# A change to a kernel

A Trainium2 kernel in Tile. Each change is traced through the code before it is run; then its result is given, and at the end why.

## The inputs

From the reference program:

~~~python
D_MODEL = 1024
BATCH = 1
SEQ = 256
DEPTH = 2
N_MIXERS = 2
MEM_LEN = 256
HEAD_DIM = 64
MEM_HEADS = 4
MEM_WIDTH = MEM_HEADS * HEAD_DIM
TOK_WIDTH = D_MODEL - MEM_WIDTH
MOBA_HEADS = TOK_WIDTH // HEAD_DIM
MOBA_BLOCK = 256
MOBA_TOPK = 3
Q_CHUNK = 128
POOL_WINDOWS = (2, 4, 8, 16)
POOL_GROUPS = len(POOL_WINDOWS)
POOL_GROUP_WIDTH = TOK_WIDTH // POOL_GROUPS
D_FF = 4 * D_MODEL
ROPE_THETA = 10000.0
EPS = 1e-6
NEG = -1e30
N_POOL_LAYERS = (DEPTH + 1) // 2
N_MOBA_LAYERS = DEPTH // 2
kernel_name = "hybrid_pool_moba_memxattn_trunk"
_drawn_inputs = setup_inputs
def setup_inputs(seed: int = 0) -> dict:
    key = jax.random.key(seed)
    ks = jax.random.split(key, 20)
    f32 = jnp.float32
    def w(k, shape, fan_in):
        return jax.random.normal(k, shape, f32) * (fan_in ** -0.5)
    def gain(k, shape):
        return 1.0 + 0.1 * jax.random.normal(k, shape, f32)
    return {
        "x": jax.random.normal(ks[0], (BATCH, SEQ, D_MODEL), f32),
        "mem": jax.random.normal(ks[1], (BATCH, MEM_LEN, D_MODEL), f32),
        "g_mix": gain(ks[2], (DEPTH, D_MODEL)),
        "g_mem": gain(ks[3], (DEPTH, D_MODEL)),
        "g_mlp": gain(ks[4], (DEPTH, D_MODEL)),
        "w_in_pool": w(ks[5], (N_POOL_LAYERS, D_MODEL, TOK_WIDTH + MEM_WIDTH), D_MODEL),
        "w_pool_group": w(ks[6], (N_POOL_LAYERS, POOL_GROUPS, POOL_GROUP_WIDTH, POOL_GROUP_WIDTH), POOL_GROUP_WIDTH),
        "pool_scale": gain(ks[7], (N_POOL_LAYERS, TOK_WIDTH)),
        "w_in_moba": w(ks[8], (N_MOBA_LAYERS, D_MODEL, 3 * TOK_WIDTH + MEM_WIDTH), D_MODEL),
        "moba_q_gain": gain(ks[9], (N_MOBA_LAYERS, HEAD_DIM)),
        "moba_k_gain": gain(ks[10], (N_MOBA_LAYERS, HEAD_DIM)),
        "w_mem_kv": w(ks[11], (DEPTH, D_MODEL, 2 * MEM_WIDTH), D_MODEL),
        "mem_q_gain": gain(ks[12], (DEPTH, HEAD_DIM)),
        "mem_k_gain": gain(ks[13], (DEPTH, HEAD_DIM)),
        "w_out": w(ks[14], (DEPTH, TOK_WIDTH + MEM_WIDTH, D_MODEL), TOK_WIDTH + MEM_WIDTH),
        "w_ff1": w(ks[15], (DEPTH, D_MODEL, D_FF), D_MODEL),
        "w_ff2": w(ks[16], (DEPTH, D_FF, D_MODEL), D_FF),
    }
def setup_inputs(seed=0):
    import zlib
    import numpy as np
    out = dict(_drawn_inputs(seed))
    spreads = {}
    factors = {'g_mem': 7.018,
     'moba_q_gain': 6.211,
     'moba_k_gain': 6.181,
     'mem_q_gain': 8.0,
     'mem_k_gain': 8.0}
    for name, (base, spread) in spreads.items():
        noise = np.random.default_rng([zlib.crc32(name.encode()), seed]).standard_normal(out[name].shape)
        drawn = base * np.exp(spread * noise) if base else spread * noise
        out[name] = __import__('jax').numpy.asarray(drawn.astype(out[name].dtype))
    for name, factor in factors.items():
        out[name] = (out[name] * factor).astype(out[name].dtype)
    return out
~~~

## The kernel

This version passes the check below.

~~~python
from contextlib import ExitStack
import numpy as np
import concourse.bass as bass
import concourse.tile as tile
from concourse import mybir
from concourse._compat import with_exitstack
from concourse.masks import make_identity
F32 = mybir.dt.float32
F32R = mybir.dt.float32r
BF16 = mybir.dt.bfloat16
AF = mybir.ActivationFunctionType
ALU = mybir.AluOpType
AX = mybir.AxisListType
PSUM = bass.MemoryType.PSUM
P = 128
D = 1024
S = 256
HD = 64
TOK = 768
MEMW = 256
NKC = D // P
EPS = 1e-6
NEG = -1e30
WINDOWS = (2, 4, 8, 16)
GMIX, GMEM, GMLP = 0, 16, 32
PSC = 48
MQG, MKG = 54, 56
QG, KG = 58, 122
NSMALL = 186
POOL_PAIRS = [(ci, co) for co in range(6) for ci in range(6)
              if (ci * P) // 192 <= (co * P + P - 1) // 192
              and (co * P) // 192 <= (ci * P + P - 1) // 192
              and ((ci * P) // 192 in ((co * P) // 192, (co * P + P - 1) // 192)
                   or (ci * P + P - 1) // 192 in ((co * P) // 192, (co * P + P - 1) // 192))]
@with_exitstack
def trunk(ctx: ExitStack, tc: tile.TileContext, x, mem, small, bands, rope, mask,
          w_in_pool, w_pool_pad, w_in_moba, w_mem_kv, w_out, w_ff1, w_ff2, out):
    nc = tc.nc
    cp = ctx.enter_context(tc.tile_pool(name="cp", bufs=1))
    rawp = ctx.enter_context(tc.tile_pool(name="rawp", bufs=6))
    wp = ctx.enter_context(tc.tile_pool(name="wp", bufs=15))
    tp = ctx.enter_context(tc.tile_pool(name="tp", bufs=2))
    st = ctx.enter_context(tc.tile_pool(name="st", bufs=2))
    accp = ctx.enter_context(tc.tile_pool(name="accp", bufs=4, space=PSUM))
    psp = ctx.enter_context(tc.tile_pool(name="psp", bufs=4, space=PSUM))
    uid = [0]
    def nm(s):
        uid[0] += 1
        return f"{s}_{uid[0]}"
    def psum():
        return psp.tile([P, 512], F32, tag="ps", name=nm("ps"))
    def accum():
        return accp.tile([P, 512], F32, tag="acc", name=nm("acc"))
    xr = cp.tile([P, 2, D], F32, tag="xr", name="xr")
    x_v = x.rearrange("(b p) d -> p b d", p=P)
    for h in range(2):
        nc.sync.dma_start(xr[:, 0, h * 512:h * 512 + 512], x_v[:, 0, h * 512:h * 512 + 512])
    sm = cp.tile([P, NSMALL], F32, tag="sm", name="sm")
    nc.sync.dma_start(sm, small)
    ident = cp.tile([P, P], F32, tag="ident", name="ident")
    make_identity(nc, ident)
    mhalf = cp.tile([P, 16], F32, tag="mhalf", name="mhalf")
    nc.gpsimd.memset(mhalf, -0.5)
    def load_raw(src):
        n = src.shape[1]
        k = src.shape[0] // P
        r = rawp.tile([P, k, n], F32, tag="raw", name=nm("raw"))
        nc.sync.dma_start(r, src.rearrange("(k p) n -> p k n", p=P))
        return r
    def split(raw, g=None):
        n = raw.shape[-1]
        hi = wp.tile([P, n], F32R, tag="hi", name=nm("hi"))
        lo = wp.tile([P, n], F32R, tag="lo", name=nm("lo"))
        if g is None:
            nc.scalar.activation(hi, raw, AF.Copy)
            nc.vector.tensor_tensor(lo, raw, hi.bitcast(F32), op=ALU.subtract)
        else:
            nc.scalar.activation(hi, raw, AF.Copy, scale=g)
            nc.vector.scalar_tensor_tensor(lo, raw, g, hi.bitcast(F32), op0=ALU.mult, op1=ALU.subtract)
        return hi, lo
    def mm3(o, a, b, start, stop):
        nc.tensor.matmul(o, a[0], b[0], start=start, stop=False)
        nc.tensor.matmul(o, a[0], b[1], start=False, stop=False)
        nc.tensor.matmul(o, a[1], b[0], start=False, stop=stop)
    def evac_split(ps, hi, lo, g=None):
        if g is None:
            nc.scalar.activation(hi, ps, AF.Copy)
            nc.vector.tensor_tensor(lo, ps, hi.bitcast(F32), op=ALU.subtract)
        else:
            nc.scalar.activation(hi, ps, AF.Copy, scale=g)
            nc.vector.scalar_tensor_tensor(lo, ps, g, hi.bitcast(F32), op0=ALU.mult, op1=ALU.subtract)
    def transpose4(src, ncol, hi, lo):
        for c0 in range(0, ncol, 4):
            n = min(4, ncol - c0)
            ps = psum()
            for c in range(n):
                nc.tensor.transpose(ps[:, c * P:(c + 1) * P], src[:, (c0 + c) * P:(c0 + c + 1) * P], ident)
            v = ps[:, :n * P].rearrange("p (c t) -> p c t", c=n)
            evac_split(v, hi[:, c0:c0 + n, :], lo[:, c0:c0 + n, :])
    def big_t(name):
        return (tp.tile([P, NKC, S], F32R, tag="thi", name=nm(name)),
                tp.tile([P, NKC, S], F32R, tag="tlo", name=nm(name)))
    def norm_stats(src, name):
        junk = st.tile([P, D], BF16, tag="junk", name=nm("junk"), bufs=1)
        m = st.tile([P, 1], F32, tag="m_" + name, name=nm("m"))
        ms = st.tile([P, 1], F32, tag="ms_" + name, name=nm("ms"))
        nc.scalar.activation(junk, src, AF.Square, scale=1.0 / 32.0, accum_out=m)
        nc.vector.tensor_scalar_add(ms, m, EPS)
        return ms
    def rsqrt(src, name):
        n = src.shape[1]
        r = st.tile([P, n], F32, tag="r_" + name, name=nm("r"))
        nc.gpsimd.tensor_tensor(r, src, mhalf[:, :n], op=ALU.pow)
        return r
    def scaled(src, f, name):
        t = st.tile([P, 1], F32, tag="s_" + name, name=nm("s"))
        nc.vector.tensor_scalar_mul(t, src, f)
        return t
    def blk(t, b, c):
        return t[0][:, c, b * P:(b + 1) * P], t[1][:, c, b * P:(b + 1) * P]
    def head_r(z, nh, eps64, name):
        sq = st.tile([P, 512], F32, tag="sq", name=nm("sq"), bufs=1)
        nc.scalar.activation(sq[:, :nh * HD], z, AF.Square)
        ss = st.tile([P, nh], F32, tag="ss", name=nm("ss"))
        nc.vector.tensor_reduce(ss, sq[:, :nh * HD].rearrange("p (h d) -> p h d", d=HD), axis=AX.X, op=ALU.add)
        t = st.tile([P, nh], F32, tag="sst", name=nm("sst"))
        nc.vector.tensor_scalar_add(t, ss, eps64)
        return rsqrt(t, name)
    def heads(ap):
        return ap.rearrange("p (h d) -> p h d", d=HD)
    def bcast(r, nh):
        return r.unsqueeze(2).to_broadcast([P, nh, HD])
    def in_chunk(t, w, c0, gcol):
        a = [accum(), accum()]
        for q in range(4):
            raw = load_raw(w[q * 256:(q + 1) * 256, c0:c0 + 512])
            for j in range(2):
                k = 2 * q + j
                p = split(raw[:, j, :], sm[:, gcol + k:gcol + k + 1])
                for b in range(2):
                    mm3(a[b], blk(t, b, k), p, k == 0, k == NKC - 1)
        return a
    mkp = ctx.enter_context(tc.tile_pool(name="mkp", bufs=1))
    def mem_kv_mm(l):
        return in_chunk(memT, w_mem_kv[l], 0, GMEM + 8 * l)
    def mem_kv_finish(l, a, pool):
        hi = pool.tile([P, 2, S], F32R, tag="mkh", name=nm("mkh"))
        lo = pool.tile([P, 2, S], F32R, tag="mkl", name=nm("mkl"))
        v = pool.tile([P, 2, MEMW], F32, tag="mv", name=nm("mv"))
        ps = psum()
        for b in range(2):
            r = head_r(a[b][:, :MEMW], 4, mem_e64[b], f"mk{b}")
            kn = st.tile([P, MEMW], F32, tag="kn", name=nm("kn"))
            nc.vector.tensor_tensor(heads(kn), heads(a[b][:, :MEMW]), bcast(r, 4), op=ALU.mult)
            nc.scalar.activation(v[:, b, :], a[b][:, MEMW:], AF.Copy, scale=mem_r[b])
            for c in range(2):
                nc.tensor.transpose(ps[:, c * S + b * P:c * S + b * P + P], kn[:, c * P:(c + 1) * P], ident)
        evac_split(ps.rearrange("p (c t) -> p c t", c=2), hi, lo, mgain[l])
        return hi, lo, v
    def mem_q(a, b, e64, qT, name):
        q = st.tile([P, MEMW], F32, tag="mq", name=nm("mq"))
        nc.scalar.activation(q, a, AF.Copy)
        r = head_r(a, 4, e64, f"mq{b}")
        ps = psum()
        for c in range(2):
            nc.tensor.transpose(ps[:, c * P:(c + 1) * P], q[:, c * P:(c + 1) * P], ident)
        evac_split(ps[:, :2 * P].rearrange("p (c t) -> p c t", c=2),
                   qT[0][:, :, b * P:(b + 1) * P], qT[1][:, :, b * P:(b + 1) * P])
        return r
    def exp_t(pool, entries, p, nbuf):
        tot = sum(e[1] for e in entries)
        o = 0
        for src, n, sc, nb, sm_ in entries:
            nc.scalar.activation(p[:, o:o + n], src, AF.Exp, bias=nb, scale=sc, accum_out=sm_)
            o += n
        ps = psum()
        for c in range(tot // P):
            nc.tensor.transpose(ps[:, c * P:(c + 1) * P], p[:, c * P:(c + 1) * P], ident)
        pT = pool.tile([P, 512], F32, tag="pT", name=nm("pT"), bufs=nbuf)
        nc.scalar.activation(pT[:, :tot], ps[:, :tot], AF.Copy)
        return pT
    def mem_scores(b, j, mq, mk, a, sums, pool, nbuf):
        ps = psum()
        rr = slice(j * HD, j * HD + HD)
        for c in range(2):
            mm3(ps[:, c * S:(c + 1) * S],
                (mq[0][rr, c, b * P:(b + 1) * P], mq[1][rr, c, b * P:(b + 1) * P]),
                (mk[0][rr, c, :], mk[1][rr, c, :]), True, True)
        mx = st.tile([P, 2], F32, tag="mx", name=nm("mx"), bufs=4)
        nc.vector.tensor_reduce(mx, ps.rearrange("p (h n) -> p h n", h=2), axis=AX.X, op=ALU.max)
        nb = st.tile([P, 2], F32, tag="nb", name=nm("nb"), bufs=4)
        nc.vector.scalar_tensor_tensor(nb, mx, -1.0, a[:, j:j + 3:2], op0=ALU.mult, op1=ALU.mult)
        p = pool.tile([P, 512], F32, tag="s", name=nm("s"), bufs=nbuf[0])
        return exp_t(pool, [(ps[:, c * S:(c + 1) * S], S, a[:, 2 * c + j:2 * c + j + 1], nb[:, c:c + 1],
                             sums[:, 2 * c + j:2 * c + j + 1]) for c in range(2)], p, nbuf[1])
    def wout_rows(l, k, xacc, catT, gcol=None):
        raw = load_raw(w_out[l][k * P:(k + 1) * P, :])
        g = None if gcol is None else sm[:, gcol:gcol + 1]
        ps_ = [split(raw[:, 0, h * 512:(h + 1) * 512], g) for h in range(2)]
        return ps_
    def wout_phase(l, order, catT, gcol):
        a = [[accum(), accum()], [accum(), accum()]]
        tail = []
        for i, k in enumerate(order):
            pieces = wout_rows(l, k, a, catT, gcol + k if gcol is not None and k < 6 else None)
            if i < 4:
                for b in range(2):
                    for h in range(2):
                        mm3(a[b][h], blk(catT, b, k), pieces[h], i == 0, False)
            else:
                tail.append((k, pieces))
        for b in range(2):
            for i, (k, pieces) in enumerate(tail):
                for h in range(2):
                    mm3(a[b][h], blk(catT, b, k), pieces[h], False, i == 3)
            yield b, a[b]
    def after_mix(accs, t):
        e2 = []
        for b, a in accs:
            for h in range(2):
                nc.vector.tensor_tensor(xr[:, b, h * 512:(h + 1) * 512], a[h], xr[:, b, h * 512:(h + 1) * 512], op=ALU.add)
            transpose4(xr[:, b, :], NKC, t[0][:, :, b * P:(b + 1) * P], t[1][:, :, b * P:(b + 1) * P])
            ms = norm_stats(xr[:, b, :], f"mlp{b}")
            r2 = st.tile([P, 1], F32, tag=f"r2{b}", name=nm("r2"))
            nc.vector.reciprocal(r2, ms)
            e2.append(r2)
        return e2
    def mlp(l, t, r2, hp, finish):
        acc = [[accum(), accum()], [accum(), accum()]]
        def ff1(g):
            z = [psum(), psum()]
            pieces = []
            for q in range(4):
                raw = load_raw(w_ff1[l][q * 256:(q + 1) * 256, g * 512:(g + 1) * 512])
                for j in range(2):
                    k = 2 * q + j
                    pieces.append(split(raw[:, j, :], sm[:, GMLP + 8 * l + k:GMLP + 8 * l + k + 1]))
            for o, w in ((0, S),) if g else ((0, P), (P, P)):
                for n in range(4):
                    for k, pc in enumerate(pieces):
                        c = (n % 2) * S + o
                        mm3(z[n // 2][:, c:c + w], (pc[0][:, n * P:(n + 1) * P], pc[1][:, n * P:(n + 1) * P]),
                            (t[0][:, k, o:o + w], t[1][:, k, o:o + w]), k == 0, k == NKC - 1)
            res = []
            for i in range(2):
                r = hp.tile([P, 512], F32, tag="r", name=nm("r"), bufs=2)
                nc.scalar.activation(r, z[i], AF.Relu)
                hh = hp.tile([P, 512], F32R, tag="hh", name=nm("hh"), bufs=4)
                nc.scalar.activation(hh, r, AF.Square)
                h = hp.tile([P, 512], F32, tag="h", name=nm("h"), bufs=2)
                nc.vector.scalar_tensor_tensor(h, z[i], 0.0, r, op0=ALU.max, op1=ALU.mult)
                hl = hp.tile([P, 512], F32R, tag="hl", name=nm("hl"), bufs=4)
                nc.vector.tensor_tensor(hl, h, hh.bitcast(F32), op=ALU.subtract)
                res.append((hh, hl))
            return res
        def ff2(g, hs):
            last = g == 7
            held = []
            def go(b, f, pieces):
                hh, hl = hs[f // 2]
                o = (f % 2) * S + b * P
                for h in range(2):
                    mm3(acc[b][h], (hh[:, o:o + P], hl[:, o:o + P]), pieces[h], g == 0 and f == 0, last and f == 3)
            for f in range(4):
                raw = load_raw(w_ff2[l][g * 512 + f * P:g * 512 + (f + 1) * P, :])
                pieces = [split(raw[:, 0, h * 512:(h + 1) * 512]) for h in range(2)]
                go(0, f, pieces)
                if last:
                    held.append(pieces)
                else:
                    go(1, f, pieces)
            if last:
                finish(0, acc[0], r2)
                for f in range(4):
                    go(1, f, held[f])
                finish(1, acc[1], r2)
        prev = ff1(0)
        for g in range(1, 8):
            cur = ff1(g)
            ff2(g - 1, prev)
            prev = cur
        ff2(7, prev)
    xT = big_t("xT")
    x_ms, x_r, x_e64 = [None, None], [None, None], [None, None]
    def mix_stats(b):
        ms = norm_stats(xr[:, b, :], f"mix{b}")
        x_ms[b] = ms
        x_r[b] = rsqrt(ms, f"mix{b}")
        x_e64[b] = scaled(ms, 64.0 * EPS, f"mix{b}")
    transpose4(xr[:, 0, :], NKC, xT[0][:, :, 0:P], xT[1][:, :, 0:P])
    with tc.tile_pool(name="l0", bufs=1) as lp:
        memT = (lp.tile([P, NKC, S], F32R, tag="mth", name="mth"),
                lp.tile([P, NKC, S], F32R, tag="mtl", name="mtl"))
        bhi = lp.tile([P, 1152], F32R, tag="bhi", name="bhi")
        aB = [accum(), accum()]
        for q in range(4):
            raw = load_raw(w_in_pool[0][q * 256:(q + 1) * 256, 512:1024])
            if q == 0:
                nc.sync.dma_start(xr[:, 1, :], x_v[:, 1, :])
                transpose4(xr[:, 1, :], NKC, xT[0][:, :, P:S], xT[1][:, :, P:S])
            for j in range(2):
                k = 2 * q + j
                p = split(raw[:, j, :], sm[:, GMIX + k:GMIX + k + 1])
                for b in range(2):
                    mm3(aB[b], blk(xT, b, k), p, k == 0, k == NKC - 1)
        for b in range(2):
            mix_stats(b)
        mem_r, mem_e64 = [], []
        for b in range(2):
            raw = load_raw(mem[b * P:(b + 1) * P, :])
            ms = norm_stats(raw[:, 0, :], f"mem{b}")
            mem_r.append(rsqrt(ms, f"mem{b}"))
            mem_e64.append(scaled(ms, 64.0 * EPS, f"mem{b}"))
            transpose4(raw[:, 0, :], NKC, memT[0][:, :, b * P:(b + 1) * P], memT[1][:, :, b * P:(b + 1) * P])
        mgain = []
        for l in range(2):
            g = cp.tile([P, 1], F32, tag=f"mg{l}", name=f"mg{l}")
            nc.vector.scalar_tensor_tensor(g, sm[:, MQG + l:MQG + l + 1], 8.0, sm[:, MKG + l:MKG + l + 1],
                                           op0=ALU.mult, op1=ALU.mult)
            mgain.append(g)
        hhi = lp.tile([P, 2, TOK], F32R, tag="hhi", name="hhi")
        hlo = lp.tile([P, 2, TOK], F32R, tag="hlo", name="hlo")
        mq = (lp.tile([P, 2, S], F32R, tag="mqh", name="mqh0"), lp.tile([P, 2, S], F32R, tag="mql", name="mql0"))
        mqa = []
        for b in range(2):
            evac_split(aB[b][:, :256], hhi[:, b, 512:], hlo[:, b, 512:], x_r[b])
            mqa.append(mem_q(aB[b][:, 256:], b, x_e64[b], mq, f"{b}"))
        mk0 = mem_kv_finish(0, mem_kv_mm(0), lp)
        for i, n in enumerate((1024, 128)):
            raw = rawp.tile([P, n], F32, tag="raw", name=nm("raw"))
            nc.sync.dma_start(raw, bands[:, i * 1024:i * 1024 + n])
            nc.gpsimd.tensor_copy(bhi[:, i * 1024:i * 1024 + n], raw)
        cat = big_t("cat")
        def mem_out(b, pTs, v, sums):
            o = psum()
            for h in range(4):
                for kb in range(2):
                    nc.tensor.matmul(o[:, h * HD:(h + 1) * HD], pTs[h % 2][:, (h // 2) * S + kb * P:(h // 2) * S + kb * P + P],
                                     v[:, kb, h * HD:(h + 1) * HD], start=kb == 0, stop=kb == 1)
            inv = st.tile([P, 4], F32, tag="inv", name=nm("inv"))
            nc.vector.reciprocal(inv, sums)
            on = st.tile([P, MEMW], F32, tag="on", name=nm("on"))
            nc.vector.tensor_tensor(heads(on), heads(o[:, :MEMW]), bcast(inv, 4), op=ALU.mult)
            transpose4(on, 2, cat[0][:, 6:8, b * P:(b + 1) * P], cat[1][:, 6:8, b * P:(b + 1) * P])
        for b in range(2):
            sums = st.tile([P, 4], F32, tag="sums", name=nm("sums"))
            pTs = [mem_scores(b, h2, mq, mk0[:2], mqa[b], sums, lp, (2, 4)) for h2 in range(2)]
            mem_out(b, pTs, mk0[2], sums)
        dhi, dlo = big_t("d")
        def band_one(o, w, c):
            first = bhi[:, w * P:(w + 1) * P]
            gen = bhi[:, 512 + w * P:512 + (w + 1) * P]
            off = bhi[:, 1024 + w * 16:1024 + (w + 1) * 16]
            flo = bhi[:, 1088 + w * 16:1088 + (w + 1) * 16]
            cs = slice(c * P, (c + 1) * P)
            h0, l0, h1, l1 = hhi[:, 0, cs], hlo[:, 0, cs], hhi[:, 1, cs], hlo[:, 1, cs]
            nc.tensor.matmul(o[:, :P], h0, first, start=True, stop=False)
            nc.tensor.matmul(o[:, :P], l0, first, start=False, stop=False)
            nc.tensor.matmul(o[:, :16], h0, flo, start=False, stop=True)
            nc.tensor.matmul(o[:, P:S], h1, gen, start=True, stop=False)
            nc.tensor.matmul(o[:, P:S], l1, gen, start=False, stop=False)
            nc.tensor.matmul(o[:, P:P + 16], h0, off, start=False, stop=False)
            nc.tensor.matmul(o[:, P:P + 16], l0, off, start=False, stop=True)
        def band_chunk(c):
            w0, w1 = (c * P) // 192, (c * P + P - 1) // 192
            ps = psum()
            band_one(ps[:, :S], w0, c)
            if w1 == w0:
                evac_split(ps[:, :S], dhi[:, c, :], dlo[:, c, :])
            else:
                band_one(ps[:, S:], w1, c)
                for j in range(2):
                    rr = slice(j * HD, (j + 1) * HD)
                    evac_split(ps[rr, j * S:(j + 1) * S], dhi[rr, c, :], dlo[rr, c, :])
        wpool = {}
        for i in range(4):
            n = min(4, 14 - 4 * i)
            raw = rawp.tile([P, n * P], F32, tag="raw", name=nm("raw"))
            nc.sync.dma_start(raw, w_pool_pad[:, i * 512:i * 512 + n * P])
            wph, wpl = split(raw)
            for j in range(n):
                wpool[POOL_PAIRS[4 * i + j]] = (wph[:, j * P:(j + 1) * P], wpl[:, j * P:(j + 1) * P])
        def group_out(co):
            ps = psum()
            cis = [ci for ci, c in POOL_PAIRS if c == co]
            for i, ci in enumerate(cis):
                mm3(ps[:, :S], wpool[(ci, co)], (dhi[:, ci, :], dlo[:, ci, :]), i == 0, i == len(cis) - 1)
            evac_split(ps[:, :S], cat[0][:, co, :], cat[1][:, co, :])
        for c in (4, 5):
            band_chunk(c) if c != 4 else None
        aA = in_chunk(xT, w_in_pool[0], 0, GMIX)
        band_chunk(4)
        for b in range(2):
            evac_split(aA[b], hhi[:, b, :512], hlo[:, b, :512], x_r[b])
        group_out(5)
        for c in (3, 2, 1, 0):
            band_chunk(c)
        aM = mem_kv_mm(1)
        for co in (4, 3, 2, 1, 0):
            group_out(co)
        mk1 = mem_kv_finish(1, aM, mkp)
        x1T = big_t("x1T")
        r2 = after_mix(wout_phase(0, (6, 7, 5, 4, 3, 2, 1, 0), cat, PSC), x1T)
    x2T = None
    def finish0(b, a, r2):
        for h in range(2):
            s = xr[:, b, h * 512:(h + 1) * 512]
            nc.vector.scalar_tensor_tensor(s, a[h], r2[b], s, op0=ALU.mult, op1=ALU.add)
        transpose4(xr[:, b, :], NKC, x2T[0][:, :, b * P:(b + 1) * P], x2T[1][:, :, b * P:(b + 1) * P])
        mix_stats(b)
    x2T = big_t("x2T")
    with tc.tile_pool(name="m0", bufs=2) as hp:
        mlp(0, x1T, r2, hp, finish0)
    with tc.tile_pool(name="l1", bufs=1) as lp:
        rp = lp.tile([P, 2, 2, 32], F32, tag="rp", name="rp")
        nc.sync.dma_start(rp, rope)
        mk = lp.tile([P, S], F32, tag="mk", name="mk")
        nc.sync.dma_start(mk, mask)
        tcs = lp.tile([P, 2, 2, 2, HD], F32, tag="tcs", name="tcs")
        for i, (gc, f) in enumerate(((QG, 1.0), (KG, 8.0))):
            for b in range(2):
                cc, ss = rp[:, b, 0, :], rp[:, b, 1, :]
                g1, g2 = sm[:, gc:gc + 32], sm[:, gc + 32:gc + 64]
                for j, (g, src, sg) in enumerate(((g1, cc, f), (g2, cc, f), (g2, ss, -f), (g1, ss, f))):
                    nc.vector.scalar_tensor_tensor(tcs[:, i, b, j // 2, (j % 2) * 32:(j % 2) * 32 + 32],
                                                   g, sg, src, op0=ALU.mult, op1=ALU.mult)
        qT = (lp.tile([P, 6, S], F32R, tag="qh", name="qh"), lp.tile([P, 6, S], F32R, tag="ql", name="ql"))
        kT = (lp.tile([P, 6, S], F32R, tag="kh", name="kh"), lp.tile([P, 6, S], F32R, tag="kl", name="kl"))
        v = lp.tile([P, 2, TOK], F32, tag="v", name="v")
        qa = [lp.tile([P, 12], F32, tag=f"qa{b}", name=f"qa{b}") for b in range(2)]
        ka = [lp.tile([P, 12], F32, tag=f"ka{b}", name=f"ka{b}") for b in range(2)]
        def rope_part(z, b, which, nh, dst):
            t1 = lp.tile([P, 512], F32, tag="t1", name=nm("t1"))
            t2 = lp.tile([P, 512], F32, tag="t2", name=nm("t2"))
            n = nh * HD
            tb = tcs[:, which, b, 0, :].unsqueeze(1).to_broadcast([P, nh, HD])
            nc.vector.tensor_tensor(heads(t1[:, :n]), heads(z), tb, op=ALU.mult)
            for half in range(2):
                o = half * 32
                tb = tcs[:, which, b, 1, o:o + 32].unsqueeze(1).to_broadcast([P, nh, 32])
                nc.vector.tensor_tensor(heads(t2[:, :n])[:, :, o:o + 32], heads(z)[:, :, 32 - o:64 - o], tb, op=ALU.mult)
            nc.vector.tensor_tensor(dst, t1[:, :n], t2[:, :n], op=ALU.add)
        def qk_evac(a, b, parts):
            r = head_r(a, 8, x_e64[b], f"qk{b}")
            rot = lp.tile([P, 512], F32, tag="rot", name=nm("rot"), bufs=2)
            for which, c0, nh, h0 in parts:
                z = a[:, c0:c0 + nh * HD]
                dst = rot[:, c0:c0 + nh * HD]
                rope_part(z, b, which, nh, dst)
                if which:
                    nc.vector.tensor_tensor(heads(dst), heads(dst), bcast(r[:, c0 // HD:c0 // HD + nh], nh), op=ALU.mult)
                else:
                    nc.vector.tensor_copy(qa[b][:, h0:h0 + nh], r[:, c0 // HD:c0 // HD + nh])
            ps = psum()
            for c in range(4):
                nc.tensor.transpose(ps[:, c * P:(c + 1) * P], rot[:, c * P:(c + 1) * P], ident)
            pv = ps.rearrange("p (c t) -> p c t", c=4)
            for which, c0, nh, h0 in parts:
                T = kT if which else qT
                cc, n = c0 // P, nh // 2
                evac_split(pv[:, cc:cc + n, :], T[0][:, h0 // 2:h0 // 2 + n, b * P:(b + 1) * P],
                           T[1][:, h0 // 2:h0 // 2 + n, b * P:(b + 1) * P])
        sums = [lp.tile([P, 16], F32, tag=f"sums{b}", name=f"sums{b}") for b in range(2)]
        pTs = [{}, {}]
        def tok_scores(b, h0, nh):
            nk = P * (b + 1)
            ps = psum()
            s = lp.tile([P, 512], F32, tag="s", name=nm("s"), bufs=3)
            mx = st.tile([P, nh], F32, tag="mx", name=nm("mx"), bufs=4)
            for j in range(nh):
                h = h0 + 2 * j
                rr = slice((h % 2) * HD, (h % 2) * HD + HD)
                o = slice(j * nk, (j + 1) * nk)
                mm3(ps[:, o], (qT[0][rr, h // 2, b * P:(b + 1) * P], qT[1][rr, h // 2, b * P:(b + 1) * P]),
                    (kT[0][rr, h // 2, :nk], kT[1][rr, h // 2, :nk]), True, True)
            for j in range(nh):
                o = slice(j * nk, (j + 1) * nk)
                nc.vector.tensor_tensor_reduce(s[:, o], ps[:, o], mk[:, S - nk:], scale=1.0, scalar=-3.0e38,
                                               op0=ALU.add, op1=ALU.max, accum_out=mx[:, j:j + 1])
            nb = st.tile([P, nh], F32, tag="nb", name=nm("nb"), bufs=4)
            nc.vector.scalar_tensor_tensor(nb, mx, -1.0, qa[b][:, h0:h0 + 2 * nh - 1:2], op0=ALU.mult, op1=ALU.mult)
            pT = exp_t(lp, [(s[:, j * nk:(j + 1) * nk], nk, qa[b][:, h0 + 2 * j:h0 + 2 * j + 1], nb[:, j:j + 1],
                             sums[b][:, h0 + 2 * j:h0 + 2 * j + 1]) for j in range(nh)], s, 8)
            for j in range(nh):
                pTs[b][h0 + 2 * j] = [pT[:, j * nk + kb * P:j * nk + (kb + 1) * P] for kb in range(b + 1)]
        cat = big_t("cat")
        def av_out(b, c0, srcs):
            n = len(srcs)
            w = n * HD
            o = psum()
            for j, lst in enumerate(srcs):
                for i, (pT, vv) in enumerate(lst):
                    nc.tensor.matmul(o[:, j * HD:(j + 1) * HD], pT, vv, start=i == 0, stop=i == len(lst) - 1)
            inv = st.tile([P, 8], F32, tag="inv8", name=nm("inv"))
            nc.vector.reciprocal(inv[:, :n], sums[b][:, c0 // HD:c0 // HD + n])
            on = lp.tile([P, 512], F32, tag="rot", name=nm("on"), bufs=2)
            nc.vector.tensor_tensor(heads(on[:, :w]), heads(o[:, :w]), bcast(inv[:, :n], n), op=ALU.mult)
            transpose4(on, n // 2, cat[0][:, c0 // P:c0 // P + n // 2, b * P:(b + 1) * P],
                       cat[1][:, c0 // P:c0 // P + n // 2, b * P:(b + 1) * P])
        a = in_chunk(x2T, w_in_moba[0], 2048, GMIX + 8)
        mq = (lp.tile([P, 2, S], F32R, tag="pT", name="mqh1", bufs=8), lp.tile([P, 2, S], F32R, tag="pT", name="mql1", bufs=8))
        mqa = []
        for b in range(2):
            mqa.append(mem_q(a[b][:, 256:], b, x_e64[b], mq, f"{b}"))
            nc.scalar.activation(v[:, b, 512:], a[b][:, :256], AF.Copy, scale=x_r[b])
        def mem_part(b):
            mp = [mem_scores(b, h2, mq, mk1[:2], mqa[b], sums[b][:, 12:16], lp, (3, 8)) for h2 in range(2)]
            av_out(b, 768, [[(mp[h % 2][:, (h // 2) * S + kb * P:(h // 2) * S + (kb + 1) * P],
                              mk1[2][:, kb, h * HD:(h + 1) * HD]) for kb in range(2)] for h in range(4)])
        def tok_out(b, h0, nh):
            av_out(b, h0 * HD, [[(pTs[b][h][kb], v[:, kb, h * HD:(h + 1) * HD]) for kb in range(b + 1)]
                                for h in range(h0, h0 + nh)])
        chunks = ((0, [(0, 0, 8, 0)]), (512, [(0, 0, 4, 8), (1, 256, 4, 0)]), (1024, [(1, 0, 8, 4)]))
        for i, (c0, parts) in enumerate(chunks):
            a = in_chunk(x2T, w_in_moba[0], c0, GMIX + 8)
            for b in range(2):
                qk_evac(a[b], b, parts)
            if i == 0:
                for b in range(2):
                    mem_part(b)
        for b in range(2):
            for j in range(2):
                tok_scores(b, 8 + j, 2)
        for b in range(2):
            tok_out(b, 8, 4)
        for j in range(2):
            tok_scores(0, j, 4)
            tok_scores(1, j, 2)
            tok_scores(1, 4 + j, 2)
        a = in_chunk(x2T, w_in_moba[0], 1536, GMIX + 8)
        for b in range(2):
            nc.scalar.activation(v[:, b, :512], a[b], AF.Copy, scale=x_r[b])
        for b in range(2):
            tok_out(b, 0, 8)
        x3T = big_t("x3T")
        r2 = after_mix(wout_phase(1, (6, 7, 4, 5, 0, 1, 2, 3), cat, None), x3T)
    with tc.tile_pool(name="m1", bufs=2) as hp:
        def finish1(b, a, r2):
            for h in range(2):
                o = hp.tile([P, 512], F32, tag="o", name=nm("o"), bufs=2)
                nc.vector.scalar_tensor_tensor(o, a[h], r2[b], xr[:, b, h * 512:(h + 1) * 512], op0=ALU.mult, op1=ALU.add)
                nc.sync.dma_start(out[b * P:(b + 1) * P, h * 512:(h + 1) * 512], o)
        mlp(1, x3T, r2, hp, finish1)
def _bands():
    t = np.arange(S)
    first = np.zeros((P, 4, P)); gen = np.zeros((P, 4, P)); off = np.zeros((P, 4, 16)); flo = np.zeros((P, 4, 16))
    for i, w in enumerate(WINDOWS):
        m = ((t[:, None] <= t[None, :]) & (t[:, None] > t[None, :] - w)) / np.minimum(t + 1, w)[None, :] - np.eye(S)
        f = m[:P, :P].astype(np.float32)
        hi = (f.view(np.uint32) + np.uint32(0x800) & np.uint32(0xFFFFF000)).view(np.float32)
        first[:, i] = hi
        flo[:, i] = (m[:P, :P] - hi)[:, :16]
        gen[:, i] = m[P:, P:]
        off[:, i] = m[:P, P:P + 16]
    return np.concatenate([a.reshape(P, -1) for a in (first, gen, off, flo)], axis=1).astype(np.float32)
def _rope():
    pos = np.arange(S, dtype=np.float32)
    inv = np.float32(10000.0) ** (-np.arange(0, HD, 2, dtype=np.float32) / np.float32(HD))
    ang = pos[:, None] * inv[None, :].astype(np.float32)
    t = np.stack([np.cos(ang), np.sin(ang)], axis=1).astype(np.float32)
    return np.ascontiguousarray(t.reshape(2, P, 2, 32).transpose(1, 0, 2, 3))
def _mask():
    m = np.zeros((P, S), np.float32)
    m[:, P:] = np.where(np.arange(P)[None, :] <= np.arange(P)[:, None], 0.0, NEG)
    return m
def _small(i):
    s = np.zeros((P, NSMALL), np.float32)
    for c, n in ((GMIX, "g_mix"), (GMEM, "g_mem"), (GMLP, "g_mlp")):
        s[:, c:c + 16] = i[n].reshape(2 * NKC, P).T
    s[:, PSC:PSC + 6] = i["pool_scale"].reshape(6, P).T
    for c, n in ((MQG, "mem_q_gain"), (MKG, "mem_k_gain")):
        s[:64, c:c + 2] = i[n].T
        s[64:, c:c + 2] = i[n].T
    s[:, QG:QG + HD] = i["moba_q_gain"].reshape(1, HD)
    s[:, KG:KG + HD] = i["moba_k_gain"].reshape(1, HD)
    return s
def _pool_pad(w):
    full = np.zeros((TOK, TOK), np.float32)
    for g in range(4):
        full[g * 192:(g + 1) * 192, g * 192:(g + 1) * 192] = w[0, g]
    return np.concatenate([full[ci * P:(ci + 1) * P, co * P:(co + 1) * P] for ci, co in POOL_PAIRS], axis=1)
def kernel(**inputs):
    import concourse.bacc as _bacc
    from concourse.bass_utils import run_bass_kernel_spmd as _run
    i = {k: np.asarray(v) for k, v in inputs.items()}
    ins = {
        "x": i["x"].reshape(S, D), "mem": i["mem"].reshape(S, D), "small": _small(i), "bands": _bands(),
        "rope": _rope(), "mask": _mask(), "w_in_pool": i["w_in_pool"], "w_pool_pad": _pool_pad(i["w_pool_group"]),
        "w_in_moba": i["w_in_moba"], "w_mem_kv": i["w_mem_kv"], "w_out": i["w_out"],
        "w_ff1": i["w_ff1"], "w_ff2": i["w_ff2"],
    }
    nc = _bacc.Bacc("TRN2", target_bir_lowering=False, num_devices=1)
    arrays, args = {}, []
    for name, a in ins.items():
        a = np.ascontiguousarray(a)
        arrays[f"in_{name}_dram"] = a
        args.append(nc.dram_tensor(f"in_{name}_dram", a.shape, mybir.dt.from_np(a.dtype), kind="ExternalInput").ap())
    args.append(nc.dram_tensor("out_0_dram", (S, D), F32, kind="ExternalOutput").ap())
    with tile.TileContext(nc) as tc:
        trunk(tc, *args)
    r = _run(nc, [arrays], core_ids=[0])
    return r.results[0]["out_0_dram"].reshape(1, S, D)
~~~

## The check

Each version is built for the chip and then run in the instruction-level simulator with its race detector on. The run must end, and the outputs must be finite and agree with the reference within bounds. A version can fail by a data race, a semaphore race, a deadlock, NaN or inf, wrong values, a read of memory that it has not written, or a refusal by the build. The simulator fills memory that was never written with NaN and refuses most reads of bytes that still belong to an earlier tile. Tile gives a tile its slot at its first write; tiles of one tag take their slots in the order in which the code first writes them, while other ready work may be reordered; a deadlock over slots is found when the kernel is built.

## Change 1, to the kernel above

~~~diff
--- before.py
+++ after.py
@@ -130,10 +130,16 @@
         return ap.rearrange("p (h d) -> p h d", d=HD)
     def bcast(r, nh):
         return r.unsqueeze(2).to_broadcast([P, nh, HD])
-    def in_chunk(t, w, c0, gcol):
+    def in_chunk(t, w, c0, gcol, c1=None):
         a = [accum(), accum()]
         for q in range(4):
-            raw = load_raw(w[q * 256:(q + 1) * 256, c0:c0 + 512])
+            if c1 is None:
+                raw = load_raw(w[q * 256:(q + 1) * 256, c0:c0 + 512])
+            else:
+                raw = rawp.tile([P, 2, 512], F32, tag="raw", name=nm("raw"))
+                for i, c in enumerate((c0, c1)):
+                    nc.sync.dma_start(raw[:, :, i * 256:(i + 1) * 256],
+                                      w[q * 256:(q + 1) * 256, c:c + 256].rearrange("(k p) n -> p k n", p=P))
             for j in range(2):
                 k = 2 * q + j
                 p = split(raw[:, j, :], sm[:, gcol + k:gcol + k + 1])
@@ -210,71 +216,90 @@
             else:
                 tail.append((k, pieces))
         for b in range(2):
-            for i, (k, pieces) in enumerate(tail):
-                for h in range(2):
+            for h in range(2):
+                for i, (k, pieces) in enumerate(tail):
                     mm3(a[b][h], blk(catT, b, k), pieces[h], False, i == 3)
-            yield b, a[b]
+                yield b, h, a[b][h]
+    def residual_t(b, h, t):
+        transpose4(xr[:, b, h * 512:(h + 1) * 512], 4, t[0][:, 4 * h:4 * h + 4, b * P:(b + 1) * P],
+                   t[1][:, 4 * h:4 * h + 4, b * P:(b + 1) * P])
     def after_mix(accs, t):
+        for b, h, a in accs:
+            s = xr[:, b, h * 512:(h + 1) * 512]
+            nc.vector.tensor_tensor(s, a, s, op=ALU.add)
+            residual_t(b, h, t)
+    def mlp_stats():
         e2 = []
-        for b, a in accs:
-            for h in range(2):
-                nc.vector.tensor_tensor(xr[:, b, h * 512:(h + 1) * 512], a[h], xr[:, b, h * 512:(h + 1) * 512], op=ALU.add)
-            transpose4(xr[:, b, :], NKC, t[0][:, :, b * P:(b + 1) * P], t[1][:, :, b * P:(b + 1) * P])
+        for b in range(2):
             ms = norm_stats(xr[:, b, :], f"mlp{b}")
             r2 = st.tile([P, 1], F32, tag=f"r2{b}", name=nm("r2"))
             nc.vector.reciprocal(r2, ms)
             e2.append(r2)
         return e2
-    def mlp(l, t, r2, hp, finish):
-        acc = [[accum(), accum()], [accum(), accum()]]
+    def mlp(l, t, hp, finish):
+        acc = []
+        def square(z, hh, hl):
+            n = z.shape[1]
+            r = hp.tile([P, 512], F32, tag="r", name=nm("r"), bufs=2)
+            nc.scalar.activation(r[:, :n], z, AF.Relu)
+            nc.scalar.activation(hh, r[:, :n], AF.Square)
+            h = hp.tile([P, 512], F32, tag="h", name=nm("h"), bufs=2)
+            nc.vector.scalar_tensor_tensor(h[:, :n], z, 0.0, r[:, :n], op0=ALU.max, op1=ALU.mult)
+            nc.vector.tensor_tensor(hl, h[:, :n], hh.bitcast(F32), op=ALU.subtract)
         def ff1(g):
-            z = [psum(), psum()]
             pieces = []
             for q in range(4):
                 raw = load_raw(w_ff1[l][q * 256:(q + 1) * 256, g * 512:(g + 1) * 512])
                 for j in range(2):
                     k = 2 * q + j
                     pieces.append(split(raw[:, j, :], sm[:, GMLP + 8 * l + k:GMLP + 8 * l + k + 1]))
-            for o, w in ((0, S),) if g else ((0, P), (P, P)):
+            def step(o, n, k):
+                pc = pieces[k]
+                mm3(o, (pc[0][:, n * P:(n + 1) * P], pc[1][:, n * P:(n + 1) * P]),
+                    (t[0][:, k, :], t[1][:, k, :]), k == 0, k == NKC - 1)
+            res = [(hp.tile([P, 512], F32R, tag="hh", name=nm("hh"), bufs=4),
+                    hp.tile([P, 512], F32R, tag="hl", name=nm("hl"), bufs=4)) for _ in range(2)]
+            if g == 0:
+                z = [accum() for _ in range(4)]
+                for k0 in (0, 4):
+                    for n in range(4):
+                        for k in range(k0, k0 + 4):
+                            step(z[n][:, :S], n, k)
                 for n in range(4):
-                    for k, pc in enumerate(pieces):
-                        c = (n % 2) * S + o
-                        mm3(z[n // 2][:, c:c + w], (pc[0][:, n * P:(n + 1) * P], pc[1][:, n * P:(n + 1) * P]),
-                            (t[0][:, k, o:o + w], t[1][:, k, o:o + w]), k == 0, k == NKC - 1)
-            res = []
+                    c = slice((n % 2) * S, (n % 2) * S + S)
+                    square(z[n][:, :S], res[n // 2][0][:, c], res[n // 2][1][:, c])
+                return res
             for i in range(2):
-                r = hp.tile([P, 512], F32, tag="r", name=nm("r"), bufs=2)
-                nc.scalar.activation(r, z[i], AF.Relu)
-                hh = hp.tile([P, 512], F32R, tag="hh", name=nm("hh"), bufs=4)
-                nc.scalar.activation(hh, r, AF.Square)
-                h = hp.tile([P, 512], F32, tag="h", name=nm("h"), bufs=2)
-                nc.vector.scalar_tensor_tensor(h, z[i], 0.0, r, op0=ALU.max, op1=ALU.mult)
-                hl = hp.tile([P, 512], F32R, tag="hl", name=nm("hl"), bufs=4)
-                nc.vector.tensor_tensor(hl, h, hh.bitcast(F32), op=ALU.subtract)
-                res.append((hh, hl))
+                z = psum()
+                for n in (2 * i, 2 * i + 1):
+                    for k in range(NKC):
+                        step(z[:, (n % 2) * S:(n % 2) * S + S], n, k)
+                square(z, *res[i])
             return res
         def ff2(g, hs):
             last = g == 7
+            if g == 0:
+                acc.extend([[accum(), accum()], [accum(), accum()]])
             held = []
-            def go(b, f, pieces):
+            def go(b, h, f, pieces):
                 hh, hl = hs[f // 2]
                 o = (f % 2) * S + b * P
-                for h in range(2):
-                    mm3(acc[b][h], (hh[:, o:o + P], hl[:, o:o + P]), pieces[h], g == 0 and f == 0, last and f == 3)
+                mm3(acc[b][h], (hh[:, o:o + P], hl[:, o:o + P]), pieces[h], g == 0 and f == 0, last and f == 3)
             for f in range(4):
                 raw = load_raw(w_ff2[l][g * 512 + f * P:g * 512 + (f + 1) * P, :])
-                pieces = [split(raw[:, 0, h * 512:(h + 1) * 512]) for h in range(2)]
-                go(0, f, pieces)
-                if last:
-                    held.append(pieces)
-                else:
-                    go(1, f, pieces)
+                held.append([split(raw[:, 0, h * 512:(h + 1) * 512]) for h in range(2)])
+                if not last:
+                    for b in range(2):
+                        for h in range(2):
+                            go(b, h, f, held[f])
             if last:
-                finish(0, acc[0], r2)
-                for f in range(4):
-                    go(1, f, held[f])
-                finish(1, acc[1], r2)
+                for b in range(2):
+                    for h in range(2):
+                        for f in range(4):
+                            go(b, h, f, held[f])
+                        finish(b, h, acc[b][h])
         prev = ff1(0)
+        r2.extend(mlp_stats())
         for g in range(1, 8):
             cur = ff1(g)
             ff2(g - 1, prev)
@@ -400,17 +425,17 @@
             group_out(co)
         mk1 = mem_kv_finish(1, aM, mkp)
         x1T = big_t("x1T")
-        r2 = after_mix(wout_phase(0, (6, 7, 5, 4, 3, 2, 1, 0), cat, PSC), x1T)
-    x2T = None
-    def finish0(b, a, r2):
-        for h in range(2):
-            s = xr[:, b, h * 512:(h + 1) * 512]
-            nc.vector.scalar_tensor_tensor(s, a[h], r2[b], s, op0=ALU.mult, op1=ALU.add)
-        transpose4(xr[:, b, :], NKC, x2T[0][:, :, b * P:(b + 1) * P], x2T[1][:, :, b * P:(b + 1) * P])
-        mix_stats(b)
+        after_mix(wout_phase(0, (6, 7, 5, 4, 3, 2, 1, 0), cat, PSC), x1T)
     x2T = big_t("x2T")
+    r2 = []
+    def finish0(b, h, a):
+        s = xr[:, b, h * 512:(h + 1) * 512]
+        nc.vector.scalar_tensor_tensor(s, a, r2[b], s, op0=ALU.mult, op1=ALU.add)
+        residual_t(b, h, x2T)
+        if h:
+            mix_stats(b)
     with tc.tile_pool(name="m0", bufs=2) as hp:
-        mlp(0, x1T, r2, hp, finish0)
+        mlp(0, x1T, hp, finish0)
     with tc.tile_pool(name="l1", bufs=1) as lp:
         rp = lp.tile([P, 2, 2, 32], F32, tag="rp", name="rp")
         nc.sync.dma_start(rp, rope)
@@ -510,37 +535,34 @@
         def tok_out(b, h0, nh):
             av_out(b, h0 * HD, [[(pTs[b][h][kb], v[:, kb, h * HD:(h + 1) * HD]) for kb in range(b + 1)]
                                 for h in range(h0, h0 + nh)])
-        chunks = ((0, [(0, 0, 8, 0)]), (512, [(0, 0, 4, 8), (1, 256, 4, 0)]), (1024, [(1, 0, 8, 4)]))
-        for i, (c0, parts) in enumerate(chunks):
-            a = in_chunk(x2T, w_in_moba[0], c0, GMIX + 8)
+        def head_scores(h0):
             for b in range(2):
-                qk_evac(a[b], b, parts)
+                for j in range(2):
+                    tok_scores(b, h0 + j, 2)
+        for i in range(3):
+            a = in_chunk(x2T, w_in_moba[0], 256 * i, GMIX + 8, c1=768 + 256 * i)
+            for b in range(2):
+                qk_evac(a[b], b, [(0, 0, 4, 4 * i), (1, 256, 4, 4 * i)])
             if i == 0:
                 for b in range(2):
                     mem_part(b)
-        for b in range(2):
-            for j in range(2):
-                tok_scores(b, 8 + j, 2)
+            head_scores(4 * i)
         for b in range(2):
             tok_out(b, 8, 4)
-        for j in range(2):
-            tok_scores(0, j, 4)
-            tok_scores(1, j, 2)
-            tok_scores(1, 4 + j, 2)
         a = in_chunk(x2T, w_in_moba[0], 1536, GMIX + 8)
         for b in range(2):
             nc.scalar.activation(v[:, b, :512], a[b], AF.Copy, scale=x_r[b])
         for b in range(2):
             tok_out(b, 0, 8)
         x3T = big_t("x3T")
-        r2 = after_mix(wout_phase(1, (6, 7, 4, 5, 0, 1, 2, 3), cat, None), x3T)
+        after_mix(wout_phase(1, (6, 7, 4, 5, 0, 1, 2, 3), cat, None), x3T)
     with tc.tile_pool(name="m1", bufs=2) as hp:
-        def finish1(b, a, r2):
-            for h in range(2):
-                o = hp.tile([P, 512], F32, tag="o", name=nm("o"), bufs=2)
-                nc.vector.scalar_tensor_tensor(o, a[h], r2[b], xr[:, b, h * 512:(h + 1) * 512], op0=ALU.mult, op1=ALU.add)
-                nc.sync.dma_start(out[b * P:(b + 1) * P, h * 512:(h + 1) * 512], o)
-        mlp(1, x3T, r2, hp, finish1)
+        r2 = []
+        def finish1(b, h, a):
+            o = hp.tile([P, 512], F32, tag="o", name=nm("o"), bufs=2)
+            nc.vector.scalar_tensor_tensor(o, a, r2[b], xr[:, b, h * 512:(h + 1) * 512], op0=ALU.mult, op1=ALU.add)
+            nc.sync.dma_start(out[b * P:(b + 1) * P, h * 512:(h + 1) * 512], o)
+        mlp(1, x3T, hp, finish1)
 def _bands():
     t = np.arange(S)
     first = np.zeros((P, 4, P)); gen = np.zeros((P, 4, P)); off = np.zeros((P, 4, 16)); flo = np.zeros((P, 4, 16))
~~~

### Trace

1. Hunks in order.
- `in_chunk` gains `c1`: one `raw` tile `[P, 2, 512]` filled by two DMAs of 256 columns each.
- `wout_phase` closes each `(b, h)` accumulator on its own and yields it; `residual_t` transposes one half row block; `after_mix` loses its stats, which go to `mlp_stats`.
- `mlp` loses the argument `r2`. `ff1(0)` takes four `acc` banks instead of two `ps` banks; `acc` for `ff2` is taken at `g == 0`; the last `ff2` runs `(b, h, f)`.
- `x2T`, `r2` and `finish0` are regrouped; `finish1` works per half.
- Layer 1: the q/k chunks pair four q heads with four k heads; `head_scores(4 * i)` follows each chunk; the scores for heads 0 to 7 move ahead of `tok_out(b, 8, 4)`. Tags touched: `pT`, `ps`, `s`, `mx`, `nb`.

2. `in_chunk` with `c1`. At q=0, i=0 the columns are 0:256 and 768:1024; at i=2 they are 512:768 and 1280:1536. Q occupies 0:768 and K 768:1536, so every column is inside its range. The two DMAs fill `raw[:, :, 0:256]` and `raw[:, :, 256:512]`, hence all 1024 floats per partition, no more than the slot already holds. `split(raw[:, j, :], ...)` reads only written bytes.

3. `wout_phase` and the residual. Accumulators start in the first four entries of `order` with `i == 0`; the tail runs `i` 0 to 3 with stop at `i == 3`. Each `a[b][h]` is its own bank `[P, 512]`, so the per-half order disturbs no other group's written bits. The tail keeps 4×2 = 8 `hi` slots of 15. `residual_t(b, 1, t)` writes chunks 4:8 from `xr` columns 512:1024, four chunks, which is one `transpose4` trip. Sound.

4. Does `ff1(0)` collide on `acc`? It writes four banks after the four of `wout_phase`, each of which is released by its add in `after_mix`. `square` reads them, after which `ff2(0)` writes its four. Between these, `ff1(1)` uses `ps`. No cycle arises, since `square` on `z[n]` needs only `r`, `h`, `hh`, `hl`. `ff1(0)` needs at most eight `hi` pieces live at once over its two `k0` passes, below 15. Each `z[n][:, :S]` has start at k=0 and stop at k=7, alone in its bank. `res[n // 2]` is written in halves 0:256 and 256:512, both before `ff2(0)` reads.

5. Who fills `r2` before it is read? `r2.extend(mlp_stats())` runs before any `ff2(7)`. In layer 0, `r2 = []` precedes `mlp(0, ...)`; before `mlp(1, ...)` the trunk scope rebinds `r2`, and both `mlp` and `finish1` see that same variable. `mlp_stats` reads `xr` after both `after_mix` halves and before `finish0` rewrites it, a dependency that Tile tracks. In `ff2(7)`, `held` keeps 8 pieces of 15.

6. Evacuation of q and k. Parts `(0, 0, 4, 4i)` and `(1, 256, 4, 4i)` give `cc` 0 and 2, n=2, destination chunks 2i:2i+2 of `qT` and `kT`. At i=1 these are chunks 2:4, heads 4 to 7. `qa[b][:, 4i:4i+4]` is written before `head_scores(4 * i)` reads it. `tok_scores(b, h0 + j, 2)` covers heads h0+j and h0+j+2, so four calls cover four heads for both blocks. For b=1 each head takes nk=256 columns, total 512, one bank. Data order holds.

7. How many `pT` slots stay live? The tag has `bufs=8`. `mqh1` and `mql1` take two, `mem_part` four in total; all six are finished when `mem_part` ends, as `mq` is last read by `mem_scores` and `mp` by `av_out`. Then `head_scores(0)` writes 4 tiles: (0,0), (0,1), (1,0), (1,1). Their readers come through `pTs[b][h]`, and the only reader for heads 0 to 3 is `tok_out(b, 0, 8)`. `head_scores(4)` writes 4 more, with the same sole reader. Live: 8 of 8.

8. `head_scores(8)` needs a ninth tile. Its write is `nc.scalar.activation(pT[:, :tot], ps[:, :tot], AF.Copy)` in `exp_t`, which must wait until one of heads 0 to 7 is released. Before the change the heads 8 to 11 took four slots, `tok_out(b, 8, 4)` freed them, and six tiles then held heads 0 to 7: a peak of at most 8 with a release that needed nothing later.

9. Could the scheduler bring `tok_out(0, 0, 8)` forward, as its values do not depend on heads 8 to 11? It needs `v[:, b, :512]` from the chunk at 1536, which uses `acc`, and that part may proceed. But `av_out` opens `o = psum()`, tag `ps`, and first writes of one tag follow code order. Ahead of it in that order stand the transposes `ps` of the four `head_scores(8)` calls and the `o` of `tok_out(b, 8, 4)`. The `o` of `tok_out(0, 8, 4)` is first written by `nc.tensor.matmul(o[...], pT, vv, ...)` with `pT` from heads 8 and up, which have no slot. So the `o` of `tok_out(0, 0, 8)` cannot be first written before it.

10. A second lock sits on the same path. Each of the four `exp_t` calls of `head_scores(8)` holds a `ps` bank of transposed probabilities until its copy into `pT`. With `bufs=4` those four fill the pool, so no bank is left for any `o` even without step 9's order.

11. The cycle is therefore: ninth `pT` waits for a release by `tok_out(b, 0, 8)`; that waits for its `ps` bank behind `tok_out(0, 8, 4)`; that waits for the ninth `pT`. No values or timing enter into it.

12. Remaining places: `finish1` uses `o` with two slots, each freed by its output DMA; `mix_stats(b)` runs only when `h` is 1, after both halves of `xr` are final. Neither brings a fault.

13. Weighing: the arithmetic, the PSUM groups and the bytes hold. The one fault is slot exhaustion of `pT`, 12 tiles live against 8, with the releasing reader locked behind the blocked writer on every schedule. The forecast is a deadlock over slots, found when the kernel is built.

Verdict before the run: it deadlocks (chance of passing: 4 in 100).

### Result

The version deadlocked.

~~~text
DeadlockException: Deadlock detected!
Tile hi_1071_4612 (needed by I-4614, InstActivation from kernel.py::78) is waiting for a slot of tag 'hi' of pool 'wp' (bufs=15); all of that tag's slots are held by hi_1030_4430, hi_1032_4434, hi_1035_4452, hi_1037_4456, hi_1040_4474, hi_1042_4478, hi_1045_4484, hi_1047_4488, hi_1050_4494, hi_1052_4498, hi_1055_4504, hi_1057_4508, hi_1064_4598, hi_1066_4602, hi_1069_4608.
Tile raw_1122_4808 (needed by I-4809, InstDMACopy from kernel.py::68) is waiting for a slot of tag 'raw' of pool 'rawp' (bufs=6); all of that tag's slots are held by raw_1068_4606, raw_1073_4616, raw_1078_4626, raw_1107_4778, raw_1112_4788, raw_1117_4798.
Tile pT_956_4140 (needed by I-4141, InstActivation from kernel.py::186) is waiting for a slot of tag 'pT' of pool 'l1' (bufs=8); all of that tag's slots are held by pT_824_3656, pT_830_3676, pT_836_3698, pT_842_3720, pT_890_3898, pT_896_3918, pT_902_3940, pT_908_3962.
Tile inv_1006_4339 (needed by I-4340, InstReciprocal from kernel.py::520) is waiting for a slot of tag 'inv8' of pool 'st' (bufs=2); all of that tag's slots are held by inv_976_4211, inv_980_4229.
If the tiles on a line above must be live at the same time, raise bufs= for their tag or give some of them another tag.
  line 621, in kernel: with tile.TileContext(nc) as tc:
~~~

## Trying a fix

Steps 7 to 11 found this fault. `pT_956_4140` is the ninth tile; the eight holders, from `pT_824_3656` to `pT_962`'s predecessor `pT_908_3962`, serve heads 0 to 7. A repair must free four slots by running `tok_out(b, 8, 4)` before the last scores; `v[:, b, 512:]` already exists.

~~~diff
--- before.py
+++ after.py
@@ -540,14 +540,15 @@
                 for j in range(2):
                     tok_scores(b, h0 + j, 2)
-        for i in range(3):
+        for i in (2, 0, 1):
             a = in_chunk(x2T, w_in_moba[0], 256 * i, GMIX + 8, c1=768 + 256 * i)
             for b in range(2):
                 qk_evac(a[b], b, [(0, 0, 4, 4 * i), (1, 256, 4, 4 * i)])
-            if i == 0:
+            if i == 2:
                 for b in range(2):
                     mem_part(b)
             head_scores(4 * i)
-        for b in range(2):
-            tok_out(b, 8, 4)
+            if i == 2:
+                for b in range(2):
+                    tok_out(b, 8, 4)
         a = in_chunk(x2T, w_in_moba[0], 1536, GMIX + 8)
         for b in range(2):
~~~

Heads 8 to 11 now come first, and `tok_out(b, 8, 4)` takes its `ps` banks before any score of heads 0 to 7. Those scores then hold exactly 8 `pT` tiles, and the chunk at 1536 needs none. Space is unchanged, and each head's `qT`, `kT` and `qa` are written before use. The `hi` and `raw` waits should be consequences. The remaining risk is a fault in the second `mlp`, but layer 0 uses the same body. Chance of passing: 91 in 100.

The patched version passed the check.

The run confirms that the build orders every tile and that the outputs agree; the patched version was not run on a chip. It cures the fault and gives up only the ascending chunk order: scores still follow each chunk. No run tested the loop order and the moved `tok_out` apart. Two slips: no `pT_962` is printed, the holders simply end at `pT_908_3962`; and "must free four slots by running `tok_out(b, 8, 4)`" is too strong, since earlier readers of other heads could free them.

## Why change 1 failed

The deciding rule is the stated one: tiles of one tag are first written in code order, so a reader that needs a new `ps` bank cannot pass an earlier reader whose input has no slot. Before the change, `tok_out(b, 8, 4)` stood after the scores of its own heads and before those of heads 0 to 7. It could always run and give back its four slots.

On a chip. The build stops while the instructions are being ordered, so no program exists and nothing reaches a chip.

The trace in hindsight. The cause reached is the real one, and the passing run bears it out. Steps 7 to 9 decided it: eight tiles live, a ninth wanted, the sole reader of the eight later in the code and queued on `ps`. The message prints no `ps` wait, and step 10's four held banks are not printed either. It does print three waits the trace never named, for `hi`, for `raw` and for the two slots of `inv8`. The waits for `hi` and `raw` belong to later code: the twelve oldest holders of `hi` are weight pieces of `wout_phase(1, ...)`, which wait for `cat`. The wait for `inv8` follows from the cycle and does not close it, because the matmuls that read `pT` do not read `inv`. The two holders of `inv8` also settle that both reciprocals of `tok_out(b, 8, 4)` had been ordered, and so the exponentials of the four `exp_t` calls of `head_scores(8)`, which write the sums they read.

To carry over. When producers are moved ahead of their consumers, count the tiles of each tag live until their last readers in code order, and check whether a reader that has to free a slot queues on any shared tag behind an instruction that needs the blocked tile.
